# A change to a kernel

A Trainium2 kernel in raw Bass. Each change is traced through the code before it is run; then its result is given, and at the end why.

## The inputs

From the reference program:

~~~python
D_MODEL = 1024
BATCH = 1
SEQ = 512
DEPTH = 1
CHUNK = 64
SSD_HEADS = 16
SSD_HEAD_DIM = 64
SSD_INNER = SSD_HEADS * SSD_HEAD_DIM
SSD_GROUPS = 2
SSD_STATE = 128
SSD_CONV = 4
SSD_SCAN_CHUNK = CHUNK
CONV_DIM = SSD_INNER + 2 * SSD_GROUPS * SSD_STATE
SB_HEADS = 16
SB_HEAD_DIM = 64
SB_INNER = SB_HEADS * SB_HEAD_DIM
SB_BLOCK = 128
N_BRANCH = 2
IN_SIZES = (SSD_INNER, CONV_DIM, SSD_HEADS, SB_INNER, SB_INNER, SB_INNER, SB_INNER, N_BRANCH * D_MODEL)
IN_COLS = sum(IN_SIZES)
EPS = 1e-6
NSA_HEADS = 8
NSA_KV_GROUPS = 2
NSA_HEAD_DIM = 64
CMP_LEN = 32
CMP_STRIDE = 16
CMP_HIDDEN = 128
SLC_LEN = 64
N_SELECT = 16
WINDOW = 512
Q_BLOCK = 128
FORCE_SCORE = 1e4
HGRN_HEADS = 4
HGRN_KEY_DIM = 128
HGRN_VAL_DIM = 128
HGRN_CHUNK = 64
D_FF = -(-8 * D_MODEL // (3 * 256)) * 256
RMS_EPS = 1e-6
NSA_WIDTH = NSA_HEADS * NSA_HEAD_DIM
NSA_KV_WIDTH = NSA_KV_GROUPS * NSA_HEAD_DIM
HGRN_KEY_WIDTH = HGRN_HEADS * HGRN_KEY_DIM
HGRN_VAL_WIDTH = HGRN_HEADS * HGRN_VAL_DIM
def setup_inputs(seed=0):
    out = dict(first_inputs(seed))
    for name, value in second_inputs(seed + 1).items():
        if name != "x":
            out[name + "_2"] = value
    return out
def setup_inputs(seed=0):
    import zlib
    import numpy as np
    out = dict(_drawn_inputs(seed))
    spreads = {}
    factors = {'b_gate': 8.0,
     'd_skip': 2.67,
     'norm_mix_2': 6.008,
     'q_norm_2': 8.0,
     'k_norm_2': 8.0,
     'cmp_pos_k_2': 3.506,
     'hgrn_lb_logits_2': 3.363,
     'hgrn_o_norm_2': 8.0,
     'norm_ffn_2': 16.727,
     'cmp_pos_v_2': 6.54}
    for name, (base, spread) in spreads.items():
        noise = np.random.default_rng([zlib.crc32(name.encode()), seed]).standard_normal(out[name].shape)
        drawn = base * np.exp(spread * noise) if base else spread * noise
        out[name] = jnp.asarray(drawn.astype(out[name].dtype))
    for name, factor in factors.items():
        out[name] = (out[name] * factor).astype(out[name].dtype)
    return out
~~~

## The kernel

This version passes the check below. Parts that the changes do not touch are left out, as marked.

~~~python
from contextlib import ExitStack
import numpy as np
import concourse.bass as bass
from concourse import mybir
ALU = mybir.AluOpType
ACT = mybir.ActivationFunctionType
AX = mybir.AxisListType
F32 = mybir.dt.float32
F32R = mybir.dt.float32r
BF16 = mybir.dt.bfloat16
U8 = mybir.dt.uint8
P = 128
T = 512
D = 1024
NT = T // P
NK = D // P
EPS = 1e-6
NEG = -1e30
HD = 64
SCALE = HD ** -0.5
# ... lines 21 to 24 left out
SH = 16
# ... lines 26 to 49 left out
def plan():
# ... lines 51 to 61 left out
    def token(w, col, kind, half, src, k0=0, kn=NK):
# ... lines 63 to 72 left out
    def turn(name, t, half):
        return ("turn", name, t, half, tile("turn", (name, t, half)))
# ... lines 75 to 108 left out
    for half in range(2):
# ... lines 110 to 126 left out
    rows_ = normed(["out1", "mix"])
# ... lines 128 to 140 left out
        levels = [("level", h, n, tile("level", (h, n))) for n in range(LEVELS + 1)] + [("hout", h, tile("hout", h))]
# ... lines 142 to 152 left out
        for half in range(2):
# ... lines 154 to 162 left out
BLOCKS, TILES, STEPS = plan()
# ... lines 164 to 180 left out
def plan_tiles():
    begun, done, ended, end = [], [], [], {}
    for s in STEPS:
# ... lines 184 to 187 left out
        elif s[0] in ("turn", "small", "smallturn", "qkturn", "level", "hout"):
# ... lines 189 to 195 left out
            elif s[0] == "turn":
                end[s[-1]] = ("split", s)
            else:
                ended.append(s[-1])
    count = {"V": 0, "S": 0}
    for g in ended:
        who = READER[TILES[g][0]]
# ... lines 203 to 209 stand in the diff
        i = uses[banks] = uses.get(banks, -1) + 1
        bank[g] = banks[i % len(banks)]
        before[g] = last.get(bank[g])
        last[bank[g]] = g
    return bank, before, {g: i + 1 for i, g in enumerate(done)}, end
def level_tile(h, n):
    return TILES.index(("level", (h, n)))
# ... lines 217 to 251 left out
    order, need, last = [], {}, {}
# ... lines 253 to 276 left out
SPLITS, SPLIT_NEED = plan_splits()
# ... lines 278 to 288 left out
VEC = Columns([("b_gate", 16), ("conv_w", 48), ("conv_b", 12), ("dt_bias", 16), ("a_log", 16), ("d_skip", 16),
               ("q_norm", 1), ("k_norm", 3), ("lower", 8),
               ("fold_dt", SH), ("fold_gates", 24)])
CST2 = Columns([("w2", 2 * HD), ("pos", CL), ("heads", 4), ("one", 64)])
CMASK0 = 484
# ... lines 294 to 299 stand in the diff
TURNS = [s for s in SPLITS if s[0] in ("turn", "nsa")]
def block_of(kind):
    return min(n for n, b in enumerate(BLOCKS) if TILES[b["tiles"][0]][0] == kind)
def end_of(kind, i=None):
    ends = [END[g] for g, (k, j) in enumerate(TILES) if k == kind and i in (None, j)]
    return max(ends)
T_READY = [sum(s[0] == "tile" for s in PRODUCTS[:p + 1]) for p in range(len(PRODUCTS))]
def emit(nc, dram, spill, out):
    ctx = ExitStack()
    with ctx:
        def sb(name, shape, dt=F32):
            return ctx.enter_context(nc.sbuf_tensor(name, shape, dt))
        def sem(name):
            return ctx.enter_context(nc.semaphore(name))
# ... lines 314 to 330 left out
        def mem(kb, shape, of=arena):
            n = int(np.prod(shape))
            v = of[:, int(kb * 256):int(kb * 256) + n]
            assert kb * 256 + n <= ARENA, (kb, shape)
            if len(shape) == 2:
                v = v.rearrange("p (a b) -> p a b", b=shape[1])
            if len(shape) == 3:
                v = v.rearrange("p (a b c) -> p a b c", b=shape[1], c=shape[2])
            return v
# ... lines 340 to 344 left out
        bank = [ctx.enter_context(nc.psum_tensor(f"bank{i}", [P, 512], F32)) for i in range(8)]
# ... lines 346 to 354 left out
        after = cstb[:, CSTB.at("after")]
# ... lines 356 to 369 left out
        qf = mem(0, [NK, T])
        q_hilo = mem(88, [2, T], rounded_arena)
        k_lo = mem(92, [2, T], rounded_arena)
        def k_hihi(h):
            i = h // 2
            kb = (30, 28, 30)[h] if h < 3 else 72 + 2 * (i - 1) if h % 2 else 28 if i == 2 else 72 + 2 * (i - 3)
            return mem(kb, [T], rounded_arena)
# ... lines 377 to 383 stand in the diff
        csig = mem(52, [2, T])
        cx = mem(56, [2, T])
        sgt = mem(68, [2, T])
# ... lines 387 to 396 stand in the diff
        oraw = mem(0, [NT, D])
        xres = mem(32, [NT, D])
        npost = mem(52, [D])
        xn = mem(16, [NT, D])
        x2 = mem(72, [NT, D])
# ... lines 402 to 442 left out
        nss = {"x": small(4), "y": small(8)}
# ... lines 444 to 454 left out
        s_w = [sem(f"s_w{i}") for i in range(2)]
        s_sw = sem("s_small_weights")
        s_cst, s_ident = sem("s_constants"), sem("s_identity")
        s_tri, s_hg = sem("s_decays_spread"), sem("s_hgrn_gated")
        s_x = [sem(f"s_x{t}") for t in range(NT)]
        s_row = {name: sem("s_row_" + name) for name in ROWS}
        s_yz, s_spill, s_back = sem("s_gated"), sem("s_residual_stored"), sem("s_residual_back")
        s_kc2, s_pos, s_posr = sem("s_kc_spread"), sem("s_positions_hidden"), sem("s_positions_read")
        s_hi, s_lo = sem("s_weights_hi"), sem("s_weights_lo")
        s_shi, s_slo = sem("s_small_hi"), sem("s_small_lo")
        s_blk, s_tile = sem("s_block_used"), sem("s_tile_summed")
        s_end = {"V": sem("s_tile_read_v"), "S": sem("s_tile_read_s")}
        s_split = sem("s_chunk_split")
        s_round = sem("s_chunk_rounded")
        s_sg = sem("s_sigmoid")
        s_conv, s_csig, s_cx = sem("s_conv"), sem("s_conv_sigmoid"), sem("s_conv_silu")
        s_aux = sem("s_aux_summed")
        s_auxend = {"V": sem("s_aux_read_v"), "S": sem("s_aux_read_s")}
        s_ss, s_rec, s_rt, s_norm = sem("s_squares"), sem("s_mean"), sem("s_root"), sem("s_normed")
# ... lines 474 to 480 stand in the diff
        s_res, s_zero = sem("s_residual"), sem("s_zero")
        s_vc, s_ac, s_pc = sem("s_vector_chain"), sem("s_scalar_chain"), sem("s_pool_chain")
        s_out = sem("s_stored")
        s_hid4, s_hidz = sem("s_hidden_repeated"), sem("s_hidden_zero")
        s_late, s_hc = sem("s_late_constants"), sem("s_hgrn_constants")
        s_hid, s_gelu, s_kc, s_kct, s_kcr, s_vcd = (sem("s_hidden"), sem("s_gelu"), sem("s_kc"), sem("s_kc_turned"),
                                                    sem("s_kc_read"), sem("s_vc_ready"))
        s_cqk, s_cs, s_ce, s_cp, s_ctr, s_cpt = (
            sem("s_cmp_logits"), sem("s_cmp_shifted"), sem("s_cmp_exp"), sem("s_cmp_weights"), sem("s_cmp_turned"),
            sem("s_cmp_wT"))
        s_nqk, s_nmx, s_np, s_nw, s_ntr, s_npt, s_npv, s_nm = (
            sem("s_nsa_logits"), sem("s_nsa_max"), sem("s_nsa_exp"), sem("s_nsa_weights"), sem("s_nsa_turned"),
            sem("s_nsa_wT"), sem("s_nsa_summed"), sem("s_nsa_out"))
        s_nf, s_pads = sem("s_nsa_factors"), sem("s_nsa_pads_zero")
        s_hlb, s_hlev = sem("s_lower"), sem("s_hgrn_operands")
# ... lines 496 to 509 left out
        def ended(g):
            who, n = END[g]
            if who == "split":
                return s_split, SPLITS.index(n) + 1
            return s_end[who], n
# ... lines 515 to 530 left out
        def _(sp):
# ... lines 532 to 537 left out
            sp.dma_start(swraw[:, 0:NK * SH], dram["w_dt"]).then_inc(s_sw, 16)
            for n in range(NB):
                for i in range(2):
                    if n >= 1:
                        sp.wait_ge(s_lo, 2 * n + i - 1)
                    cols = piece(n, i)
                    sp.dma_start(wraw[i][:, 0:cols.stop - cols.start], dram["wblk"][n][:, cols]).then_inc(s_w[i], 16)
# ... lines 545 to 551 left out
                if n == LATE:
                    sp.wait_ge(s_pv, SH * NT)
# ... lines 554 to 571 left out
                if n == block_of("out2"):
                    sp.wait_ge(*ended(tile_of("hout", HH - 1)))
                    sp.wait_ge(s_split, SPLITS.index(("nsa", UNITS + NSA_LAG)) + 1)
# ... lines 575 to 577 left out
            for half in range(2):
                for t in range(NT):
                    sp.wait_ge(*ended(LAST_DOWN + 4 * half + t))
                    cols = slice(512 * half, 512 * half + 512)
                    sp.dma_start(by_token(out)[:, t, cols], x2[:, t, cols]).then_inc(s_out, 16)
            sp.wait_ge(s_out, 16 * 2 * NT)
        @block.tensor
        def _(pe):
            def mm(o, lhsT, rhs, start, stop, **kw):
                return nc.tensor.matmul(o, lhsT, rhs, start=start, stop=stop, **kw)
# ... lines 588 to 593 stand in the diff
                    pe.wait_ge(s_auxend[who], n)
                return bank[4 + AUX.slot(key)]
            split = [0]
            def need_split(n):
                if n > split[0]:
                    pe.wait_ge(s_split, n)
# ... lines 600 to 630 left out
            def turn(name, t, half, g):
                src = {"x": xt, "y": xs, "mix": xn, "hgrn": mixt, "ffn": xn}[name]
# ... lines 633 to 659 left out
            def qkturn(i, g):
                pe.wait_ge(s_norm, norm_no("qk", NT - 1))
                free_bank(g)
                for t in range(NT):
                    src = qn_[:, t, i, :] if i < 4 else kst[:, t, P * (i - 4):P * (i - 4) + P]
# ... lines 665 to 697 left out
            def cmp(qt, i):
                if i == 0:
                    pe.wait_ge(s_kcr, 1)
                    if qt == 0:
                        pe.wait_ge(s_vcd, 1)
                        pe.wait_ge(*ended(tile_of("turn_qk", 5)))
                    if qt >= 1:
                        pe.wait_ge(s_cs, qt)
                    for h in range(NH):
                        g, r = divmod(h, 4)
                        rows_ = slice(HD * g, HD * g + HD)
# ... lines 709 to 719 left out
            def nsa(u):
                def turned(v, b):
# ... lines 722 to 729 left out
                    for b_ in both:
                        for kb in range(kend // P):
                            o = kend * b_ + P * kb if kend <= 256 else P * kb
                            last = nc.tensor.transpose(bank[BANK_WT][:, o:o + P], np_[v % 3][:, b_, P * kb:P * kb + P], ident)
                    last.then_inc(s_ntr, len(both))
                def summed(v, b):
                    qt, h = divmod(v, NH)
                    out_ = bank[BANK_O]
# ... lines 738 to 744 stand in the diff
                        mm(out_[:, :], identb, zerob[:, 0:1].to_broadcast([P, 512]), True, False, skip_group_check=True)
                        for g in range(NG):
                            for r in range(4):
                                mm(out_[HD * g:HD * g + HD, P * r:P * r + P], vcd[:, g, r, :], cpT[:, qt, g, :],
                                   False, False, skip_group_check=True)
                    pe.wait_ge(s_npt, 2 * v + b + 1)
                    g, r = divmod(h, 4)
# ... lines 752 to 758 left out
                if u < UNITS:
# ... lines 760 to 768 left out
                    if kend <= 256:
                        ps = bank[BANK_LOGITS + u % 2][:, 0:2 * kend].rearrange("p (a b) -> p a b", b=kend)
                        mm(ps, qT[:, r, P * qt:P * qt + P], kpad[g][:, :, 0:kend], True, False)
                        mm(ps[:, :, kend - P:kend], identb, after.unsqueeze(1).to_broadcast([P, 2, P]), False, True)                            .then_inc(s_nqk, 2)
                    else:
                        for b in range(2):
                            ps = nsa_logits(u, b)
                            mm(ps, qT[:, r, P * qt:P * qt + P], kpad[g][:, b, 0:kend], True, False)
                            mm(ps[:, kend - P:kend], identb, after, False, True).then_inc(s_nqk, 1)
# ... lines 778 to 785 left out
            def level(h, n, g):
# ... lines 787 to 794 left out
                elif w < P:
                    up = lambda ap: ap.rearrange("p (a b c) -> p a b c", b=2, c=w)[:, :, 1, :]
                    rows_ = HD if w == HD else P
# ... lines 798 to 808 left out
            def hout(h, g):
# ... lines 810 to 822 left out
            def xturn(c):
                pe.wait_ge(s_cx, c + 1)
                ps = free_aux(("xturn", c))
                src = cx[:, c % 2, :] if c < 8 else bct[:, c - 8, :]
# ... lines 827 to 829 left out
            def ssd_decay():
# ... lines 831 to 833 left out
                mm(ps[:, 64:128], ones, adt, True, True).then_inc(s_aux, 1)
            def ssd(c, part):
                ts = slice(P * c, P * c + P)
                def y_diag(j):
                    pe.wait_ge(s_attn, 4 * c + j + 1)
                    if j == 0:
                        pe.wait_ge(s_xd, 2 * c + 1)
                        if c >= 1:
                            pe.wait_ge(s_y, c)
# ... lines 843 to 853 left out
                if part < 4:
# ... lines 855 to 860 left out
                    mm(ps[:, :], ones_r, b_lo[:, n % 4, :], False, True).then_inc(s_aux, 1)
                    if part >= 1:
                        y_diag(part - 1)
                if part == 4:
                    if c > 0:
                        pe.wait_ge(s_st, 2 * c)
                        for g in range(2):
                            ps = free_aux(("y_off", c, g))
                            mm(ps[:, :], bct[:, 2 + g, ts], state[:, g, :], True, True).then_inc(s_aux, 1)
# ... lines 870 to 876 left out
            def stick(u):
                if u < SH * NT:
                    h, qt = divmod(u, NT)
                    kend = P * (qt + 1)
                    if u >= 2:
                        pe.wait_ge(s_sig, u - 1)
# ... lines 883 to 886 left out
                    if u == 0:
                        pe.wait_ge(*end_sem("v"))
                        need_split(max(SPLITS.index(x) for x in SPLITS if x[:2] == ("turn", "y")) + 1)
                    queries = q_hilo[:, h % 2, P * qt:P * qt + P]
                    mm(ps[:, 0:kend], queries, k_hihi(h)[:, 0:kend], True, False)
                    mm(ps[:, 0:kend], queries, k_lo[:, h % 2, 0:kend], False, False)
# ... lines 893 to 899 stand in the diff
                        last = nc.tensor.transpose(bank[BANK_WT][:, P * kb:P * kb + P], sb_w[:, v % 3, P * kb:P * kb + P], ident)
                    last.then_inc(s_tr, 1)
                v = u - SB_LAG - 1
                if 0 <= v < SH * NT:
# ... lines 904 to 913 stand in the diff
                if s[0] == "gemm":
                    gemm(*s[1:])
                if s[0] == "turn":
                    turn(*s[1:])
                if s[0] == "small":
                    small_block(s[1], s[2], SH if s[1] == "dt" else 24)
# ... lines 920 to 944 left out
        def _(act):
# ... lines 946 to 951 left out
            def round_weights(n, i):
# ... lines 953 to 957 left out
                cols = piece(n, i)
                A(whi[n % 2][:, cols], wraw[i][:, 0:cols.stop - cols.start], ACT.Copy).then_inc(s_hi, 1)
            def round_small(kind):
                cols = NK * (SH if kind == "dt" else 24)
# ... lines 962 to 965 left out
                A(halves_of_small(cols)[:, :, 0, :], small_by_chunk(cols), ACT.Copy).then_inc(s_shi, 1)
            def sigmoid(g, kind, i):
                k = SIG_TILES.index(g)
                if k >= 2:
                    o = SIG_TILES[k - 2]
                    act.wait_ge(*ended(o + CONSUMER[TILES[o][0]]))
# ... lines 972 to 976 left out
            def conv_sigmoid(i):
# ... lines 978 to 980 left out
                A(csig[:, i % 2, :], cacc[:, i % 2, :], ACT.Sigmoid).then_inc(s_csig, 1)
            def tile(g):
# ... lines 983 to 995 left out
                if kind in SIGMOID:
                    if kind == "z" and i == (0, 0):
                        act.wait_ge(s_y, NT)
# ... lines 999 to 1004 left out
                if kind == "kv":
                    src = ps[:, :].rearrange("p (a b c) -> p a b c", b=2, c=P)
                    pair = lambda ap: ap.rearrange("p (a b) -> p a b", b=P)
                    A(pair(kst[:, i[0], :]), src[:, :, 0, :], ACT.Copy)
                    A(vpad[:, i[0], :, 0:HD], src[:, :, 1, 0:HD], ACT.Copy)
                    A(vpad[:, i[0], :, P:P + HD], src[:, :, 1, HD:P], ACT.Copy).then_inc(s_end["S"], 1)
                if kind == "qn":
                    A(qt_[:, i[0], :], ps[:, :], ACT.Copy).then_inc(s_end["S"], 1)
                if kind == "kcv":
                    A(kcf[:, i, :], ps[:, :], ACT.Copy).then_inc(s_end["S"], 1)
                    if i == 1:
                        act.wait_ge(*ended(g))
                        for g_ in range(NG):
                            for later in range(2):
                                act.dma_start(kc2[HD * later:HD * later + HD, :, g_, 0:T - later],
                                              kcf[HD * g_:HD * g_ + HD, :, later:T]).then_inc(s_kc2, 16)
                if kind == "hi":
                    A(hit[:, i[0], :], ps[:, :], ACT.Copy).then_inc(s_end["S"], 1)
                if kind == "k":
                    A(kf[:, i, :], ps[:, :], ACT.Copy).then_inc(s_end["S"], 1)
                if kind == "q":
                    A(qf[:, i, :], ps[:, :], ACT.Copy).then_inc(s_end["S"], 1)
# ... lines 1027 to 1032 stand in the diff
                    if i == (0, 0):
                        act.wait_ge(s_mg, NK)
                    link(A(sgt[:, 0, :], ps[:, :], ACT.Square, accum_out=sso[:, 2 * t + half:2 * t + half + 1]))
                    act.sem_inc(s_end["S"], 1)
            def root(name, t):
                act.wait_ge(s_rec, NORMS.index((name, t)) + 1)
# ... lines 1039 to 1041 left out
            def norm(name, t):
# ... lines 1043 to 1047 left out
                    act.wait_ge(s_norm, norm_no("out1", t))
                if name == "ffn":
                    act.wait_ge(*ended(tile_of("out2", (t, 1))))
                src, junk = {"x": (xt, junks["x"]), "y": (xs, junks["y"]), "mix": (xres, xn), "ffn": (x2, xn)}.get(name, (0, 0))
# ... lines 1052 to 1058 stand in the diff
            def turn(name, t, half, g):
                act.wait_ge(s_tile, DONE[g])
                A(ACTS[FILLS[name]][0][:, 4 * half:4 * half + 4, P * t:P * t + P],
                  bank[BANK[g]][:, :].rearrange("p (a b) -> p a b", b=P), ACT.Copy).then_inc(s_round, 1)
            def stack(h, i):
                own, other = head_rows(h)
                if h >= 2 and i == 0:
                    act.wait_ge(s_qk, NT * (h - 1))
# ... lines 1067 to 1071 left out
                if i == 2:
                    A(q_hilo[own, h % 2, :], qf[own, h // 2, :], ACT.Copy).then_inc(s_khi, 1)
            def stick(u):
                if u < SH * NT:
# ... lines 1076 to 1088 stand in the diff
                if 0 <= v < SH * NT:
                    kend = P * (v % NT + 1)
                    act.wait_ge(s_tr, v + 1)
# ... lines 1092 to 1094 left out
            def dt_part(i):
                if i == 1:
                    act.wait_ge(s_dte, 1)
                    A(t64[1], t64[1], ACT.Exp).then_inc(s_ex, 1)
                    A(aexp, V("a_log", 0, SH), ACT.Exp).then_inc(s_ex, 1)
# ... lines 1100 to 1102 left out
            def small_gates(g):
                act.wait_ge(s_tile, DONE[g])
                A(gl, bank[BANK[g]][:, 0:96], ACT.Sigmoid).then_inc(s_end["S"], 1)
            def compress(i):
# ... lines 1107 to 1114 left out
                if i == 3:
                    act.wait_ge(s_kct, 1)
                    A(kcT, bank[4][:, 0:32], ACT.Copy, scale=V("k_norm", 0)).then_inc(s_kcr, 1)
# ... lines 1118 to 1154 left out
            for s in STEPS:
                if s == ("apply", "x", NT - 1):
                    round_small("dt")
                if s[0] == "small":
# ... lines 1159 to 1162 left out
                    cols = 2 * SH if s[1] == "dt" else 48
# ... lines 1164 to 1245 left out
        def _(dve):
# ... lines 1247 to 1257 left out
            def rest_of_weights(n, i):
# ... lines 1259 to 1261 left out
                cols = piece(n, i)
                v.tensor_tensor(wlo[n % 2][:, cols], wraw[i][:, 0:cols.stop - cols.start], f32(whi[n % 2][:, cols]),
                                ALU.subtract).then_inc(s_lo, 1)
            def rest_of_small(kind):
                dve.wait_ge(s_shi, 1 if kind == "dt" else 2)
                cols = SH if kind == "dt" else 24
                v.tensor_tensor(halves_of_small(cols)[:, :, 1, :], small_by_chunk(cols), f32(halves_of_small(cols)[:, :, 0, :]),
                                ALU.subtract).then_inc(s_slo, 1)
            def conv(i, g):
                dve.wait_ge(*ended(g))
# ... lines 1272 to 1289 left out
            def tile(g):
# ... lines 1291 to 1298 left out
                if kind == "z":
                    t, half = i
# ... lines 1301 to 1305 left out
                    dve.wait_ge(s_yz, 4 * half + t + 1)
                    dve.sem_inc(s_end["V"], 1)
                if kind in ("y_ssd", "y_sb"):
                    dve.wait_ge(s_tile, DONE[g])
                    k = SIG_TILES.index(g - 1)
# ... lines 1311 to 1316 stand in the diff
                        v.tensor_tensor(mg[:, i, :], mg[:, i, :], sg, ALU.add).then_inc(s_mg, 1)
                        dve.wait_ge(s_mg, i + 1)
                        dve.sem_inc(s_end["V"], 1)
                if kind == "hg":
                    dve.wait_ge(*sigmoid_ready(g))
                    link(v.tensor_tensor(hgt[:, i[0], :], ps[:, :], sgt[:, SIG_TILES.index(g) % 2, :], ALU.mult))
# ... lines 1323 to 1343 left out
                if kind in ("out2", "down"):
                    t, half = i if kind == "out2" else (i[0], i[1][1])
# ... lines 1346 to 1349 left out
                    v.tensor_tensor(x, x, ps[:, :], ALU.add).then_inc(s_end["V"], 1)
# ... lines 1351 to 1355 left out
                if kind == "ff_up":
# ... lines 1357 to 1363 left out
                    v.tensor_tensor(b_lo[:, i[1], :], tt[:, p % 2, :], f32(b_hi[:, i[1], :]), ALU.subtract).then_inc(s_split, 1)
                if kind == "z_sb":
                    k = SIG_TILES.index(g)
                    p = PRODUCTS.index(("tile", g))
# ... lines 1368 to 1374 stand in the diff
                    dve.sem_inc(s_end["V"], 1)
                    dve.wait_ge(s_tround, p + 1)
                    v.tensor_tensor(b_lo[:, i, :], tt[:, p % 2, :], f32(b_hi[:, i, :]), ALU.subtract).then_inc(s_split, 1)
            def norm(name, t):
                a, n = norm_cols(name, t)
                r = nss[name][0:32 if name == "kc" else P, a:a + n]
                w = {"y": 512, "qk": HD, "kc": HD, "hgrn": P}.get(name, D)
                if name == "out1":
                    dve.wait_ge(*ended(tile_of("out1", (t, 1))))
# ... lines 1384 to 1386 left out
                elif name == "qk":
                    if t == 0:
                        dve.wait_ge(s_spill, 16 * NT)
                    dve.wait_ge(*ended(tile_of("kv", (t, 0))))
                    dve.wait_ge(*ended(tile_of("qn", (t, 0))))
# ... lines 1392 to 1400 left out
                else:
                    dve.wait_ge(*ended(tile_of("hout", HH - 1)))
# ... lines 1403 to 1406 left out
            def apply(name, t):
# ... lines 1408 to 1418 left out
                if name in ("mix", "ffn"):
                    src = {"mix": xres, "ffn": x2}[name]
# ... lines 1421 to 1463 left out
            def cmp(qt, i):
# ... lines 1465 to 1467 left out
                gate = gl[:, 24 * qt:24 * qt + 24].rearrange("p (a b) -> p b a", b=3)[:, 0, :]
# ... lines 1469 to 1514 left out
            def level(h, n):
# ... lines 1516 to 1552 left out
                        dve.wait_ge(s_tile, DONE[tile_of("hout", h - 1)])
# ... lines 1554 to 1608 left out
            def ssd(c, part):
# ... lines 1610 to 1614 left out
                if part < 4:
                    dve.wait_ge(s_auxend["S"], AUX.ends[AUX.at[("decay", c, part)]][1])
                    e = ee[:, part % 2, :, :]
                    v.tensor_tensor(e, e, sc[:, part // 2, :].unsqueeze(1).to_broadcast([P, 4, P]), ALU.mult).then_inc(s_attn, 1)
                if part == 4:
# ... lines 1620 to 1635 left out
                    ins.then_inc(s_y, 1)
# ... lines 1637 to 1650 left out
            def stack(h, i):
                own, other = head_rows(h)
                if i == 0:
                    dve.wait_ge(s_khi, 3 * h + 1)
                    v.tensor_tensor(k_lo[own, h % 2, :], kf[own, h // 2, :], f32(k_hihi(h)[own, :]), ALU.subtract).then_inc(s_klo, 1)
                else:
                    dve.wait_ge(s_khi, 3 * h + 3)
                    v.tensor_tensor(q_hilo[other, h % 2, :], qf[own, h // 2, :], f32(q_hilo[own, h % 2, :]), ALU.subtract)\
                        .then_inc(s_klo, 1)
# ... lines 1660 to 1687 stand in the diff
                if s[0] == "norm":
                    norm(*s[1:])
                if s[0] == "apply":
                    apply(*s[1:])
                if s[0] == "turn":
                    split_turned(s, FILLS[s[1]], slice(4 * s[3], 4 * s[3] + 4), s[2], bank[BANK[s[4]]])
# ... lines 1694 to 1698 left out
                if s[0] == "pos":
                    v.tensor_scalar(V("q_norm"), V("q_norm"), SCALE, None, ALU.mult)
                    v.tensor_tensor(lbs, V("lower", 0, 4), V("lower", 4, 4), ALU.subtract).then_inc(s_hlb, 1)
# ... lines 1702 to 1731 left out
                if s[0] == "merge":
                    c = s[1]
                    dve.wait_ge(s_tround, PRODUCTS.index(s) + 1)
                    v.tensor_tensor(a_lo[:, c, :], mg[:, c, :], f32(a_hi[:, c, :]), ALU.subtract).then_inc(s_split, 1)
        @block.gpsimd
        def _(pool):
            g_ = nc.gpsimd
# ... lines 1739 to 1749 left out
            for s in STEPS:
# ... lines 1751 to 1757 left out
                if s[0] == "ssd" and s[2] == 0:
# ... lines 1759 to 1766 left out
                    g_.tensor_tensor(h16(xdt[:, c % 2, :]), h16(xs[:, c, :]), bc(dt_), ALU.mult).then_inc(s_xd, 1)
                    if 1 <= c:
                        pool.wait_ge(s_st, 2 * c)
                    if c < NT - 1:
                        g_.tensor_tensor(h16(xdd), h16(xs[:, c, :]), bc(dtend), ALU.mult).then_inc(s_pc, 1)
# ... lines 1772 to 1775 left out
                if s[0] == "pos":
                    pool.wait_ge(s_norm, norm_no("mix", NT - 1))
                    g_.memset(vpad[:, :, :, HD:P], 0.0).then_inc(s_pads, 1)
                    g_.memset(kpad[0], 0.0).then_inc(s_pads, 1)
                    g_.memset(kpad[1], 0.0).then_inc(s_pads, 1)
                if s[0] == "nsa" and 1 <= s[1] <= UNITS:
                    u = s[1] - 1
                    w = np_[u % 3][:, :, 0:P * (u // NH + 1)]
# ... lines 1784 to 1795 stand in the diff
    order = np.arange(2 * NH * HD)
    order[:NH * HD] = order[:NH * HD].reshape(NG, 4, HD).transpose(1, 0, 2).reshape(-1)
    w = {"w_in": (w_in[0],), "gate_ssd": (w_in[0], w_ssd_proj[0]), "gate_sb": (w_in[0], w_sb_proj[0]), "w_out": (w_out[0],),
         "w_in_2": (w_in_2[0],), "w_out_2": (w_out_2[0][order],), "w_gate_up": (w_gate_up_2[0],), "w_down": (w_down_2[0],)}
    blk = np.zeros((NB, P, BLK), w_in.dtype)
    for n, b in enumerate(BLOCKS):
        src = w[b["w"]]
# ... lines 1803 to 1808 left out
    cols = lambda a: a.reshape(-1, P).T
# ... lines 1810 to 1865 left out
~~~

## The check

Each version is built for the chip and then run in the instruction-level simulator with its race detector on. The run must end, and the outputs must be finite and agree with the reference within bounds. A version can fail by a data race, a semaphore race, a deadlock, NaN or inf, wrong values, a read of memory that it has not written, or a refusal by the build. The simulator fills memory that was never written with NaN and refuses most reads of bytes that still belong to an earlier tile.

## Change 1, to the kernel above

~~~diff
--- before.py
+++ after.py
@@ -203,7 +203,8 @@
         count[who] += 1
         end[g] = (who, count[who])
     bank, before = {}, {}
-    groups = {"turn": (4, 6, 7), "dt": (7,), "level": (2, 3), "hout": (2, 3), "turn_qk": (2, 3), "hq": (0, 1), "hf": (0, 1)}
+    groups = {"turn": (4, 6, 7), "dt": (7,), "level": (2, 3), "hout": (2, 3), "turn_qk": (2, 3), "hq": (0, 1), "hf": (0, 1),
+              "gate": (0, 1, 2), "y_ssd": (0, 1, 2)}
     uses, last = {}, {}
     for g in begun:
         banks = groups.get(TILES[g][0], (0, 1, 2, 3))
@@ -294,6 +295,7 @@
 ARENA = 24576
 STAT = 628
 BANK_LOGITS, BANK_WT, BANK_O = 4, 6, 7
+BANKS_STICK = (7, 3)
 LATE = min(n for n, b in enumerate(BLOCKS) if TILES[b["tiles"][0]][0] == "z_sb") + 1
 LAST_DOWN = len(TILES) - 8
 MERGE_AFTER = max(n for n, b in enumerate(BLOCKS) if b["w"] == "gate_sb")
@@ -377,7 +379,7 @@
         def head_rows(h):
             return slice(HD * (h % 2), HD * (h % 2) + HD), slice(HD * (1 - h % 2), HD * (1 - h % 2) + HD)
         vt = mem(32, [NT, D])
-        junks = {"x": mem(0, [NT, D]), "y": mem(52, [NT, D])}
+        junks = {"x": mem(0, [NT, D]), "y": mem(60, [2, 512])}
         rows = {"x": mem(64, [D]), "y": mem(48, [D]), "mix": mem(80, [D]), "ffn": mem(0, [D])}
         craw = mem(0, [2, T])
         cacc = mem(48, [2, T])
@@ -387,10 +389,10 @@
         adt_hi, adt_lo = b_hi[:, 4, 0:64], b_lo[:, 4, 0:64]
         ones_r = b_hi[:, 5, 0:P]
         sb_sig = mem(48, [2, T])
-        sb_fail = mem(52, [2 * 516])
+        sb_fail = mem(52, [2, T])
         sb_w = mem(57, [3, T])
         sb_wT = mem(63, [2, T])
-        zeros = mem(67.5, [1])
+        v_before = [mem(52, [NT, 512]), mem(16, [NT, 512])]
         small_t = {"dt": mem(12, [T]), "gates": mem(10, [T])}
         tt = mem(48, [2, T])
         mg = mem(16, [NK, T])
@@ -474,7 +476,9 @@
         s_dt, s_dte, s_ex = sem("s_dt"), sem("s_dt_exp"), sem("s_decays")
         s_xd = sem("s_x_dt")
         s_attn, s_yd, s_y, s_st = sem("s_ssd_attn"), sem("s_y_diag"), sem("s_y_read"), sem("s_state")
-        s_qk, s_sig, s_scan, s_wgt = sem("s_logits"), sem("s_sb_sigmoids"), sem("s_sb_products"), sem("s_sb_weights")
+        s_qk, s_sig, s_scan = sem("s_logits"), sem("s_sb_sigmoids"), sem("s_sb_sums")
+        s_vz, s_dv = sem("s_before_first_zero"), sem("s_value_steps")
+        s_vs = [sem(f"s_values_shifted{i}") for i in range(2)]
         s_tr, s_wT, s_pv, s_o = sem("s_sb_turned"), sem("s_sb_wT"), sem("s_sb_summed"), sem("s_sb_out")
         s_khi, s_klo, s_kz = sem("s_stacks_rounded"), sem("s_stacks_rest"), sem("s_stacks_zero")
         s_t, s_tround, s_mg = sem("s_product"), sem("s_product_rounded"), sem("s_merged")
@@ -588,6 +592,8 @@
             def free_bank(g):
                 if BEFORE[g] is not None:
                     pe.wait_ge(*ended(BEFORE[g]))
+                if TILES[g][0] == "z_sb":
+                    pe.wait_ge(s_o, SH)
             def free_aux(key):
                 if AUX.before(key):
                     who, n = AUX.before(key)
@@ -738,7 +744,7 @@
                     if h == 0 and b == 0:
                         if qt == 0:
                             pe.wait_ge(s_cpt, NT)
-                            pe.wait_ge(s_zero, 2)
+                            pe.wait_ge(s_zero, 1)
                             pe.wait_ge(s_pads, 3)
                         else:
                             pe.wait_ge(s_nm, qt)
@@ -893,7 +899,7 @@
                     mm(ps[:, kend - P:kend], identb, strict, False, True).then_inc(s_qk, 1)
                 v = u - SB_LAG
                 if 0 <= v < SH * NT:
-                    pe.wait_ge(s_wgt, v + 1)
+                    pe.wait_ge(s_scan, v + 1)
                     if v >= 1:
                         pe.wait_ge(s_wT, v)
                     for kb in range(v % NT + 1):
@@ -904,10 +910,12 @@
                     h, qt = divmod(v, NT)
                     pair = slice(P * (h // 2), P * (h // 2) + P)
                     pe.wait_ge(s_wT, v + 1)
-                    if v >= 1:
-                        pe.wait_ge(s_o, v)
+                    if qt == 0:
+                        pe.wait_ge(s_dv, 1 + h // 8)
+                        if h >= 2:
+                            pe.wait_ge(s_o, h - 1)
                     for kb in range(qt + 1):
-                        last = mm(bank[BANK_O][:, P * (v % 4):P * (v % 4) + P], vt[:, kb, pair],
+                        last = mm(bank[BANKS_STICK[h % 2]][:, P * qt:P * qt + P], vt[:, kb, pair],
                                   sb_wT[:, v % 2, P * kb:P * kb + P], kb == 0, kb == qt)
                     last.then_inc(s_pv, 1)
             for s in STEPS:
@@ -1027,6 +1035,12 @@
                 if kind == "v":
                     t, half = i
                     A(vt[:, t, 512 * half:512 * half + 512], ps[:, :], ACT.Copy).then_inc(s_end["S"], 1)
+                    if t == NT - 1:
+                        cols = slice(512 * half, 512 * half + 512)
+                        act.wait_ge(*ended(g))
+                        act.wait_ge(s_vz, half + 1)
+                        act.dma_start(v_before[half][1:P, :, :], vt[0:P - 1, :, cols]).then_inc(s_vs[half], 16)
+                        act.dma_start(v_before[half][0:1, 1:NT, :], vt[P - 1:P, 0:NT - 1, cols]).then_inc(s_vs[half], 16)
                 if kind == "out1":
                     t, half = i
                     A(oraw[:, t, 512 * half:512 * half + 512], ps[:, :], ACT.Copy)
@@ -1052,7 +1066,7 @@
                 if name == "y":
                     for g in range(2):
                         cols = slice(512 * g, 512 * g + 512)
-                        last = A(junk[:, t, cols], src[:, t, cols], ACT.Square, accum_out=nss[name][:, 2 * t + g:2 * t + g + 1])
+                        last = A(junk[:, g, :], src[:, t, cols], ACT.Square, accum_out=nss[name][:, 2 * t + g:2 * t + g + 1])
                     last.then_inc(s_ss, 1)
                 elif name in SQUARED:
                     A(junk[:, t, :], src[:, t, :], ACT.Square, accum_out=nss[name][:, t:t + 1]).then_inc(s_ss, 1)
@@ -1076,13 +1090,12 @@
                     kend = P * (u % NT + 1)
                     act.wait_ge(s_qk, u + 1)
                     if u >= 2:
-                        act.wait_ge(s_wgt, u - 1)
+                        act.wait_ge(s_scan, u - 1)
+                    if u == 0:
+                        act.wait_ge(s_dv, 1)
                     ps = bank[BANK_LOGITS + u % 2]
-                    f0 = 516 * (u % 2)
-                    if u < 2:
-                        act.wait_ge(s_zero, 1)
                     A(sb_sig[:, u % 2, 0:kend], ps[:, 0:kend], ACT.Sigmoid, scale=SCALE)
-                    A(sb_fail[:, f0 + 512 - kend:f0 + 512], ps[:, 0:kend], ACT.Sigmoid, scale=-SCALE).then_inc(s_sig, 1)
+                    A(sb_fail[:, u % 2, 0:kend], ps[:, 0:kend], ACT.Sigmoid, scale=-SCALE).then_inc(s_sig, 1)
                     if u % NT < 3 and u // NT + 1 < SH:
                         stack(u // NT + 1, u % NT)
                 v = u - SB_LAG
@@ -1311,6 +1324,8 @@
                     dve.wait_ge(*sigmoid_ready(g - 1))
                     sg = sgt[:, k % 2, :]
                     if kind == "y_ssd":
+                        if i == 0:
+                            dve.wait_ge(s_dv, 2)
                         v.tensor_tensor(mg[:, i, :], ps[:, :], sg, ALU.mult).then_inc(s_end["V"], 1)
                     else:
                         link(v.tensor_tensor(sg, ps[:, :], sg, ALU.mult))
@@ -1368,7 +1383,7 @@
                     dve.wait_ge(*sigmoid_ready(g))
                     if i == 0:
                         dve.wait_ge(s_tr, SH * NT)
-                        dve.wait_ge(s_o, SH * NT)
+                        dve.wait_ge(s_o, SH)
                     link(v.tensor_tensor(sgt[:, k % 2, :], ps[:, :], sgt[:, k % 2, :], ALU.mult))
                     v.tensor_tensor(tt[:, p % 2, :], qf[:, i, :], sgt[:, k % 2, :], ALU.mult).then_inc(s_t, 1)
                     dve.wait_ge(s_t, T_READY[p])
@@ -1660,28 +1675,23 @@
             def stick(u):
                 if u < SH * NT:
                     kend = P * (u % NT + 1)
-                    f0 = 516 * (u % 2)
                     if u % NT in (1, 3) and u // NT + 1 < SH:
                         stack(u // NT + 1, u % NT // 2)
                     if u == 0:
-                        for i in range(2):
-                            v.memset(sb_fail[:, 516 * i + 512:516 * i + 513], 1.0)
-                        v.memset(zeros, 0.0).then_inc(s_zero, 1)
-                        dve.wait_ge(s_zero, 1)
                         v.memset(zerob[:, :], 0.0).then_inc(s_zero, 1)
                     dve.wait_ge(s_sig, u + 1)
                     if u >= 3:
                         dve.wait_ge(s_tr, u - 2)
                     w = sb_w[:, u % 3, 0:kend]
-                    fail = sb_fail[:, f0 + 513 - kend:f0 + 513]
-                    v.tensor_tensor_scan(w[:, ::-1], fail[:, ::-1], zeros.to_broadcast([P, kend]), 1.0, ALU.mult, ALU.add)\
+                    fail, sig = sb_fail[:, u % 2, 0:kend], sb_sig[:, u % 2, 0:kend]
+                    v.tensor_tensor_scan(w[:, ::-1], fail[:, ::-1], sig[:, ::-1], 0.0, ALU.mult, ALU.add)\
                         .then_inc(s_scan, 1)
                 o = u - SB_LAG - 1
-                if 0 <= o:
-                    h, qt = divmod(o, NT)
+                if 0 <= o and o % NT == NT - 1:
+                    h = o // NT
                     rows_ = slice(HD * (h % 2), HD * (h % 2) + HD)
                     dve.wait_ge(s_pv, o + 1)
-                    v.tensor_copy(qf[rows_, h // 2, P * qt:P * qt + P], bank[BANK_O][rows_, P * (o % 4):P * (o % 4) + P]).then_inc(s_o, 1)
+                    v.tensor_copy(qf[rows_, h // 2, :], bank[BANKS_STICK[h % 2]][rows_, :]).then_inc(s_o, 1)
             for s in STEPS:
                 if s == ("apply", "x", NT - 1):
                     rest_of_small("dt")
@@ -1784,12 +1794,18 @@
                     pool.wait_ge(s_nf, u + 1)
                     g_.tensor_tensor(w, w, f2[:, 2 * (u % 2):2 * (u % 2) + 2].unsqueeze(2).to_broadcast(list(w.shape)), ALU.mult)\
                         .then_inc(s_nw, 1)
-                if s[0] == "sb" and s[1] < SH * NT:
-                    u = s[1]
-                    kend = P * (u % NT + 1)
-                    pool.wait_ge(s_scan, u + 1)
-                    w = sb_w[:, u % 3, 0:kend]
-                    g_.tensor_tensor(w, w, sb_sig[:, u % 2, 0:kend], ALU.mult).then_inc(s_wgt, 1)
+                if s[0] == "stack":
+                    turned = max(SPLITS.index(x) for x in SPLITS if x[:2] == ("turn", "y")) + 1
+                    for half in range(2):
+                        if half == 1:
+                            pool.wait_ge(s_split, turned)
+                        else:
+                            pool.wait_ge(s_y, NT)
+                        g_.memset(v_before[half][0:1, 0, :], 0.0).then_inc(s_vz, 1)
+                    for half in range(2):
+                        steps_ = vt[:, :, 512 * half:512 * half + 512]
+                        pool.wait_ge(s_vs[half], 32)
+                        g_.tensor_tensor(steps_, steps_, v_before[half], ALU.subtract).then_inc(s_dv, 1)
 def lay_out(x, norm_pre, w_in, b_gate, conv_w, conv_b, dt_bias, a_log, d_skip, ssd_norm, w_ssd_proj, w_sb_proj,
             w_out, norm_post, norm_mix_2, w_in_2, q_norm_2, k_norm_2, cmp_pos_k_2, cmp_pos_v_2, cmp_k_w1_2, cmp_k_w2_2,
             cmp_v_w1_2, cmp_v_w2_2, hgrn_lb_logits_2, hgrn_o_norm_2, w_out_2, norm_ffn_2, w_gate_up_2, w_down_2):
~~~

### Trace

1. The hunks in order.
- `groups`: `gate` and `y_ssd` tiles rotate over banks 0, 1, 2. `BANKS_STICK = (7, 3)` is added.
- `junks["y"]` shrinks to `mem(60, [2, 512])`, KiB 60 to 64. `sb_fail` becomes `[2, T]`, 52 to 56. `zeros` goes. `v_before` takes 52 to 60 and 16 to 24.
- `s_wgt` goes; `s_vz`, `s_dv` and `s_vs[0..1]` appear.
- PE: `z_sb` waits `s_o >= SH`; the NSA start waits `s_zero >= 1`; turning waits `s_scan`; the value products go to bank 7 or 3 by head.
- ACT: two shifting DMAs per half of v; the y-norm junk is indexed by g; stick waits change.
- DVE: waits `s_dv >= 2` at the first `y_ssd`; the scan takes sig with seed 0; one copy per head.
- Pool: the weight multiply goes; value differences come at step `stack`.

2. Is the algebra the same? Before: w_j = sig_j times the product of later fails. The reversed scan now gives S_j = fail_j·S_{j+1} + sig_j, seed 0, so S_j is one minus the product of fails from j onward. Then w_j = S_j − S_{j+1}, and sum w_j·v_j = sum S_j·(v_j − v_{j−1}) with v_{−1} = 0. Masked keys have sig 0 and fail 1, so S stays 0 there. Identity holds. Each `A` sigmoid is table-based, so sig + fail differs from 1 by a few ulp; the old products of fails carried errors of that kind too, and S and the differences stay fp32.

3. Is `v_before` fully written with the right token? `vt[p, t]` is token 128t + p. The first DMA fills partitions 1..127 from 0..126; the second fills partition 0, t = 1..3, from partition 127, t = 0..2; the memset fills partition 0, t = 0. The three areas are disjoint and cover [128, 4, 512]. Pool waits `s_vs[half] >= 32`, the full count of both DMAs, which are the semaphore's only increments; no partial count suffices. The DMA page's rule on completion counts is met.

4. Does a DMA read `vt` too early, or Pool overwrite it too early? ACT does `act.wait_ge(*ended(g))` for tile (3, half); its earlier copies of that half precede it on ACT's FIFO. Pool subtracts in place only after 32, so the reads are finished. PE's first product per head waits `s_dv, 1 + h // 8`: heads 0 to 7 use columns 0 to 511, heads 8 to 15 the rest. Matched.

5. Who else holds 52 to 60? Among the earlier holders, `csig` 52 to 56 and `cx` 56 to 60. Pool waits `s_y >= NT` before its memset, and the DMAs wait `s_vz >= 1`; all four SSD chunks consumed the conv results by then. The y-norm junk would have overlapped, but it now starts at 60. Afterwards `sb_fail` (52 to 56) is written by ACT after `act.wait_ge(s_dv, 1)`, and `sb_w` (57 to 63) by DVE after `s_sig >= 1`, which follows that wait. Closed by that line.

6. Who holds 16 to 24? The definition of `xs` is left out. The second memset waits for the last y turn through `turned`, which fits `xs` living there, and PE's reads of `xs` end by then. `qf` ends at 16, `k_hihi` of heads 0, 1, 2 and 4 lies at 28 to 32, and its other places start at 72. The later writer is `mg[:, 0]`, guarded by `dve.wait_ge(s_dv, 2)` at `i == 0`; later `mg` writes follow on DVE.

7. Can the junk of y race with itself? g = 0 and g = 1 use separate slots. Token block t + 1 rewrites them on ACT. ACT is strict FIFO per the Trainium skill's ScalarE queue facts; whether `root`, which waits `s_rec`, stands between the norms is on left-out lines. The two writes are by one engine and the junk is never read; their order rests on that wait of `root`.

8. PSUM banks by head. Head 0 writes bank 7, qt = 0..3 in columns 0, 128, 256, 384; head 1 writes bank 3; head 2, bank 7, waits `s_o >= 1`, the copy of head 0; head 15 waits `s_o >= 14`, the copy of head 13, last in bank 3. DVE copies head h after `s_pv >= 4h + 4`, while PE may write only the other bank. Each qt start flag clears bits of the whole bank, but earlier qt groups are closed and the data stays, as the PSUM page states. No collision.

9. Prior and parallel users of bank 3. Before stick: PE waits `end_sem("v")` and the last y split at u = 0; q and k copies precede on ACT the stacks that the logits need. During stick: `gate` and `y_ssd` avoid bank 3. After: `z_sb` waits `s_o >= 16`. Bank 7's earlier turns are covered by `need_split`. Which other kinds run beside stick is on left-out lines.

10. Does that `z_sb` wait hang? PE must have issued the last stick first. DVE's own `z_sb` line waits all of `s_o`, which DVE itself increments, so that DVE tile step lies behind the last stick in STEPS. If the gemm opens in the same step, PE is past the sticks also. The split of gemm steps is left out.

11. Does ACT hang at v (3, 1)? It waits `s_vz >= 2`, which needs all y turns, and ACT's `turn` feeds them. So y turns must stand before that tile in STEPS. The order is left out; half 0 needs only `s_y`, so only the second half rests on it. Pool's block hangs on step `stack`; printed head-0 counts (`3 * h + 1`) suit one such step. Were it repeated, the subtraction would be too; no printed line shows that.

12. Removed waits. `s_wgt` protected `sb_sig` and `sb_w`. The scan is now the only reader of `sb_sig` and `sb_fail`; ACT at u waits `s_scan >= u - 1`, meaning u − 2 has been scanned, matching two slots. `sb_w` has three slots: DVE at u waits `s_tr >= u - 2`, so u − 3 was turned. `s_zero` now totals 1, and the NSA wait asks for 1. `s_o` totals 16; the printed waits are 16 or `h - 1`.

13. Operand legality: Pool's operands are all SBUF fp32 at start partition 0, those of the subtraction with matching shapes [128, 4, 512]. The scan's two inputs start in the same quadrant. The DVE copy reads PSUM rows 0..63 or 64..127 into the same rows. The DMAs touch SBUF only, stepping partitions through dim 0. All legal.

14. Weighing: no printed line yields a fault. The remaining doubt is STEPS order, chiefly the v (3, 1) wait and the `z_sb` wait, either of which would hang. The riskiest new access is the half-0 shift into KiB 52 to 60 that the sigmoids then overwrite, closed by `act.wait_ge(s_dv, 1)`. The forecast is a pass.

Verdict before the run: it passes the check (chance of passing: 71 in 100).

### Result

The version passed the check.

## Why change 1 passed

A near version failed with a data race:

~~~text
PsumBankConflict: PSUM bank conflict (core 0): PE WRITE(bank7) and the earlier DVE READ(bank7) both use PSUM bank 7, partitions 0-31, and nothing orders them: the earlier instruction is DVE instruction #246 and engine PE is only synchronized with DVE instructions through #244.
Prior Instruction I-10910 : DVE TensorCopy wait:S[s_sb_summed]>=1 out=[dt.float32@arena_set:[[24576, 64], [1, 128]]] in=[dt.float32@bank7_set:[[512, 64], [1, 128]]]  update:S[s_sb_out]++1
[cut]
~~~

From that version to this one (the hunks that bear on the fault; 14 others are left out):

~~~diff
--- before.py
+++ after.py
@@ -295,4 +296,5 @@
 STAT = 628
 BANK_LOGITS, BANK_WT, BANK_O = 4, 6, 7
+BANKS_STICK = (7, 3)
 LATE = min(n for n, b in enumerate(BLOCKS) if TILES[b["tiles"][0]][0] == "z_sb") + 1
 LAST_DOWN = len(TILES) - 8
@@ -905,8 +911,10 @@
                     pair = slice(P * (h // 2), P * (h // 2) + P)
                     pe.wait_ge(s_wT, v + 1)
-                    if v >= 4:
-                        pe.wait_ge(s_o, v - 3)
+                    if qt == 0:
+                        pe.wait_ge(s_dv, 1 + h // 8)
+                        if h >= 2:
+                            pe.wait_ge(s_o, h - 1)
                     for kb in range(qt + 1):
-                        last = mm(bank[BANK_O][:, P * (v % 4):P * (v % 4) + P], vt[:, kb, pair],
+                        last = mm(bank[BANKS_STICK[h % 2]][:, P * qt:P * qt + P], vt[:, kb, pair],
                                   sb_wT[:, v % 2, P * kb:P * kb + P], kb == 0, kb == qt)
                     last.then_inc(s_pv, 1)
@@ -1674,13 +1684,13 @@
                         dve.wait_ge(s_tr, u - 2)
                     w = sb_w[:, u % 3, 0:kend]
-                    fail = sb_fail[:, f0 + 513 - kend:f0 + 513]
-                    v.tensor_tensor_scan(w[:, ::-1], fail[:, ::-1], zeros.to_broadcast([P, kend]), 1.0, ALU.mult, ALU.add)\
+                    fail, sig = sb_fail[:, u % 2, 0:kend], sb_sig[:, u % 2, 0:kend]
+                    v.tensor_tensor_scan(w[:, ::-1], fail[:, ::-1], sig[:, ::-1], 0.0, ALU.mult, ALU.add)\
                         .then_inc(s_scan, 1)
                 o = u - SB_LAG - 1
-                if 0 <= o:
-                    h, qt = divmod(o, NT)
+                if 0 <= o and o % NT == NT - 1:
+                    h = o // NT
                     rows_ = slice(HD * (h % 2), HD * (h % 2) + HD)
                     dve.wait_ge(s_pv, o + 1)
-                    v.tensor_copy(qf[rows_, h // 2, P * qt:P * qt + P], bank[BANK_O][rows_, P * (o % 4):P * (o % 4) + P]).then_inc(s_o, 1)
+                    v.tensor_copy(qf[rows_, h // 2, :], bank[BANKS_STICK[h % 2]][rows_, :]).then_inc(s_o, 1)
             for s in STEPS:
                 if s == ("apply", "x", NT - 1):
~~~

What the near version broke is the PSUM bank that PE fills with value products while DVE still copies it out. In the passing version the bank goes by head, `bank[BANKS_STICK[h % 2]]`, and DVE copies once per head after its fourth product, `o % NT == NT - 1`, with `dve.wait_ge(s_pv, o + 1)`. While head h is copied, head h + 1 uses the other bank. The head two later returns to it only after `pe.wait_ge(s_o, h - 1)`, where h is that returning head: head 2 waits for 1, the copy of head 0; head 15 for 14, through head 13.

The near version kept one bank, `BANK_O` (7), with four column slots, and waited only `if v >= 4: pe.wait_ge(s_o, v - 3)`. Products 1 to 3 wait for no copy. The message names the DVE copy that waits `S[s_sb_summed]>=1`, o = 0, against a PE write of bank 7 on partitions 0-31; likely product 1 to 3, since the write's columns are not shown. Separate columns do not help: the PSUM page counts by bank and quadrant, and the message applies that rule. The kernel before the change was protected by `if v >= 1: pe.wait_ge(s_o, v)`.

The trace in hindsight. The forecast was right. Step 8 decided it: the two banks alternate by head and `s_o` is counted per head; recounted, head 2 waits for 1 and head 15 for 14, as written. Step 14 ranked the half-0 value shift as the riskiest access, while the near run shows the product bank was the one that broke. Steps 6, 7, 9, 10 and 11 rested on left-out lines: the place of `xs`, `root`, the kinds beside stick, and the order of STEPS. The pass settles, for the checker, step 11's doubt about `act.wait_ge(s_vz, half + 1)` and step 10's about the `z_sb` wait: neither hangs. What a chip would do with either version is not run.

To carry over. When the wait before a PSUM write is loosened, check that the writer is ordered after every other engine's access to that bank and quadrant, not just its own columns. If banks alternate instead, recount the reader's semaphore per reuse of each bank.
